# A change to a kernel

A Trainium2 kernel in raw Bass. Each change is traced through the code before it is run; then its result is given, and at the end why.

## The inputs

From the reference program:

~~~python
D_MODEL = 1024
BATCH = 1
SEQ = 1024
DEPTH = 1
CHUNK = 64
Q_BLOCK = 128
SB_HEADS = 8
SB_HEAD_DIM = 64
SB_WIDTH = SB_HEADS * SB_HEAD_DIM
HG_HEADS = 4
HG_HEAD_DIM = 128
HG_WIDTH = HG_HEADS * HG_HEAD_DIM
N_BRANCHES = 2
IN_COLS = 3 * SB_WIDTH + 4 * HG_WIDTH + N_BRANCHES * D_MODEL
N_EXPERTS = 64
TOP_K = 8
N_GROUPS = 8
TOPK_GROUPS = 4
EXPERT_DIM = 256
SHARED_DIM = 256
ROUTED_SCALE = 2.5
DISPATCH_BLOCK = 256
N_MOD = 6
EPS = 1e-6
kernel_name = 'chunk_causal_sb_hgrn2_moe_block'
_drawn_inputs = setup_inputs
def setup_inputs(seed: int = 0) -> dict:
    key = jax.random.key(seed)
    ks = jax.random.split(key, 22)
    f32 = jnp.float32
    L, D = DEPTH, D_MODEL
    def nrm(k, shape, scale):
        return jax.random.normal(k, shape, f32) * scale
    return {
        'x': nrm(ks[0], (BATCH, SEQ, D), 1.0),
        'c': nrm(ks[1], (BATCH, D), 1.0),
        'w_ada': nrm(ks[2], (L, D, N_MOD * D), 0.5 * D ** -0.5),
        'b_ada': nrm(ks[3], (L, N_MOD * D), 0.02),
        'norm1_g': 1.0 + nrm(ks[4], (L, D), 0.02),
        'w_in': nrm(ks[5], (L, D, IN_COLS), D ** -0.5),
        'sb_q_norm_g': 1.0 + nrm(ks[6], (L, SB_HEAD_DIM), 0.02),
        'sb_k_norm_g': 1.0 + nrm(ks[7], (L, SB_HEAD_DIM), 0.02),
        'hg_lb_logits': nrm(ks[8], (DEPTH + 1, HG_WIDTH), 0.1),
        'hg_norm_g': 1.0 + nrm(ks[9], (L, HG_HEAD_DIM), 0.02),
        'w_branch_sb': nrm(ks[10], (L, SB_WIDTH, D), SB_WIDTH ** -0.5),
        'w_branch_hg': nrm(ks[11], (L, HG_WIDTH, D), HG_WIDTH ** -0.5),
        'w_out': nrm(ks[12], (L, D, D), D ** -0.5),
        'norm2_g': 1.0 + nrm(ks[13], (L, D), 0.02),
        'w_router': nrm(ks[14], (L, D, N_EXPERTS), D ** -0.5),
        'router_bias': nrm(ks[15], (L, N_EXPERTS), 0.01),
        'w_e_gate': nrm(ks[16], (L, N_EXPERTS, D, EXPERT_DIM), D ** -0.5),
        'w_e_up': nrm(ks[17], (L, N_EXPERTS, D, EXPERT_DIM), D ** -0.5),
        'w_e_down': nrm(ks[18], (L, N_EXPERTS, EXPERT_DIM, D), EXPERT_DIM ** -0.5),
        'w_s_gate': nrm(ks[19], (L, D, SHARED_DIM), D ** -0.5),
        'w_s_up': nrm(ks[20], (L, D, SHARED_DIM), D ** -0.5),
        'w_s_down': nrm(ks[21], (L, SHARED_DIM, D), SHARED_DIM ** -0.5),
    }
def setup_inputs(seed=0):
    import zlib
    import numpy as np
    out = dict(_drawn_inputs(seed))
    spreads = {}
    factors = {'norm1_g': 4.263,
     'sb_q_norm_g': 23.255,
     'sb_k_norm_g': 25.587,
     'hg_lb_logits': 7.787,
     'hg_norm_g': 6.083,
     'norm2_g': 7.397,
     'router_bias': 5.227}
    for name, (base, spread) in spreads.items():
        noise = np.random.default_rng([zlib.crc32(name.encode()), seed]).standard_normal(out[name].shape)
        drawn = base * np.exp(spread * noise) if base else spread * noise
        out[name] = __import__('jax').numpy.asarray(drawn.astype(out[name].dtype))
    for name, factor in factors.items():
        out[name] = (out[name] * factor).astype(out[name].dtype)
    return out
~~~

## The kernel

This version passes the check below. Parts that the changes do not touch are left out, as marked.

~~~python
from contextlib import ExitStack
import concourse.bass as bass
import concourse.mybir as mybir
F32 = mybir.dt.float32
BF16 = mybir.dt.bfloat16
I32 = mybir.dt.int32
U32 = mybir.dt.uint32
ALU = mybir.AluOpType
ACT = mybir.ActivationFunctionType
AX = mybir.AxisListType.X
P = 128
BANK = 512
# ... lines 13 to 16 left out
def build_program(nc, x, c, w_ada, b_ada, norm1_g, w_in, sb_q_norm_g, sb_k_norm_g, hg_lb_logits,
                  hg_norm_g, w_branch_sb, w_branch_hg, w_out, norm2_g, w_router, router_bias,
                  w_e_gate, w_e_up, w_e_down, w_s_gate, w_s_up, w_s_down, out):
    T, D = x.shape[1], x.shape[2]
    KD = D // P
    TT = T // P
    SBW, HGW = w_branch_sb.shape[1], w_branch_hg.shape[1]
    DH = sb_q_norm_g.shape[1]
    HEADS_HG = HGW // P
    PAIRS = SBW // P
    CH = 64
    NCH = T // CH
    NE, _, FE = w_e_gate.shape[1:]
# ... lines 30 to 40 left out
    with ctx:
        def sb(name, shape, dt=F32):
            return ctx.enter_context(nc.sbuf_tensor(name, shape, dt))
        def sem(name):
            return ctx.enter_context(nc.semaphore(name))
        arena = sb("arena", [P, 49152])
        def part(off, *shape):
            n = 1
            for s in shape:
                n *= s
            flat = arena[:, off:off + n]
            if len(shape) == 1:
                return flat
            names = "abcd"[:len(shape)]
            kw = {names[i]: shape[i] for i in range(1, len(shape))}
            return flat.rearrange(f"p ({' '.join(names)}) -> p {' '.join(names)}", **kw)
# ... lines 57 to 63 stand in the diff
        vtok, itok = tok_out["v"], tok_out["i"]
        chunk_w = [part(A_W + 1024 * r, KD, P) for r in range(4)]
        hgb = [{nm: part(A_HG + 6144 * b + 1024 * i, T) for i, nm in
                enumerate(("qs", "ks", "qg", "kl", "ktok", "sg"))} for b in range(2)]
        o_sb, o_hg = part(A_O, PAIRS, T), part(A_O + 4096, HEADS_HG, T)
        states = part(A_O, NCH, P)
        sc_hg = part(A_O + 2048, BANK)
        o_raw = part(A_O + 2560, T)
        a_e = [part(A_HG + 512 * r, BANK) for r in range(2)]
        a_nlk = [part(A_HG + 1024 + 512 * r, BANK) for r in range(4)]
        a_lb = [part(A_HG + 3072 + 512 * r, BANK) for r in range(4)]
        a_p = [part(A_HG + 5120 + 512 * r, BANK) for r in range(4)]
# ... lines 76 to 89 left out
        h2T = part(A_O, KD, T)
# ... lines 91 to 95 left out
        r_sco, r_cho, r_cm, r_mask, r_gate, r_m8, r_sl, r_x = r_
# ... lines 97 to 106 left out
        ident, later, before, ones, blk = (sb(n, [P, P]) for n in ("ident", "later", "before", "ones", "blk"))
        causal = sb("causal", [P, CH])
        scanm = sb("scanm", [P, NCH, CH], BF16)
        tmp = sb("tmp", [P, 2 * T])
        T1, T2 = tmp[:, 0:T], tmp[:, T:2 * T]
        sqx = sb("sqx", [P, BANK])
        sq_t = [part(A_O + 3584, BANK), sqx[:, :]]
        run = [[tmp[:, (2 * hh + b) * BANK:(2 * hh + b + 1) * BANK] for b in range(2)] for hh in range(2)]
        padtab = sqx[:, 0:2 * P].rearrange("p (i c) -> p i c", c=2)
        c_col, sc_col, g1_col = (sb(n, [P, KD]) for n in ("c_col", "sc_col", "g1_col"))
        bcol = sb("bcol", [P, 2, KD])
        sh1, s1 = sb("sh1", [P, KD]), sb("s1", [P, KD])
        gq, gk, gn = (sb(n, [P, 1]) for n in ("gq", "gk", "gn"))
        lbl, lbx = sb("lbl", [P, 2, HEADS_HG]), sb("lbx", [P, 4, HEADS_HG])
        ss, rsq, rst = sb("ss", [P, 2 * TT]), sb("rsq", [P, 2 * TT]), sb("rst", [P, 1])
        eps_c = sb("eps_c", [P, 3])
        decay2 = sb("decay2", [P, 2, NCH])
# ... lines 124 to 137 stand in the diff
        zrow = part(A_HG + 10240, D)
        ps = [ctx.enter_context(nc.psum_tensor(f"ps{b}", [P, BANK], F32)) for b in range(8)]
        h2_d = nc.dram_tensor("h2_rows", (T, D), F32, kind="Internal").ap()
        tab_d = nc.dram_tensor("slot_table", (P * SLOT_TILES, 2), F32, kind="Internal").ap()
        filled = sem("bank_filled")
        act_evac, dve_evac = sem("act_evac"), sem("dve_evac")
        act_chain, dve_chain, pool_chain = sem("act_chain"), sem("dve_chain"), sem("pool_chain")
# ... lines 145 to 151 stand in the diff
        x_sq, xn_ready = sem("x_sq"), sem("xn_ready")
        mod1_ready = sem("mod1_ready")
        row_guess, guess = sem("row_rsqrt_guess"), sem("rsqrt_guess")
# ... lines 155 to 160 left out
        p_ready, p_masked = sem("p_ready"), sem("p_masked")
# ... lines 162 to 168 left out
        h2_out = [sem(f"h2_out{r}") for r in range(2)]
        wr_in, ws_in = sem("wr_in"), sem("ws_in")
# ... lines 171 to 175 left out
        ew_in = [[sem(f"ew_in{b}_{i}") for i in range(3)] for b in range(2)]
# ... lines 177 to 183 left out
        y_ps, y_sb = sem("y_in_psum"), sem("y_in_sbuf")
        y_out = [sem(f"y_out{b}") for b in range(2)]
        jobs, where = [], {}
# ... lines 187 to 231 stand in the diff
            for g in range(2):
                for q, j in enumerate(range(4 * g + 3, -1, -1)):
                    for hh in range(2):
                        steps.append((hp, g, j, hh, q, max(0, P * (j - 4 * g)), j >= 4 * g))
        NS = len(steps)
        turn_last = [m for m, s in enumerate(steps) if s[2] == 0 and s[3] == 1]
        n_diag = [0]
        for s in steps:
            n_diag.append(n_diag[-1] + s[6])
        for m in range(-LAG_S, NS + LAG_O):
            if m + LAG_S < NS:
                job("z", m + LAG_S)
            if 0 <= m < NS:
                job("s", m)
            if m >= LAG_O and m - LAG_O < NS:
                job("o", m - LAG_O)
                hp, g, j, hh, *_ = steps[m - LAG_O]
                if j == 0 and hh == 1:
                    job("a2", 2 * hp + g)
        for dc in range(KD):
# ... lines 252 to 272 stand in the diff
        def emptier(j):
            k = j[0]
            if k == "tr1":
                return "A" if j[1] % 2 else "V"
            if k == "pt":
                return "A" if j[2] % 2 else "V"
            if k == "mg":
                return "A" if j[1] in ("gs", "gh") else "V"
            if k == "o":
                return ""
            return "A" if k in ("pj", "oh", "tr2", "rt", "sg") else "V"
# ... lines 284 to 298 left out
        def wait_emptied(eng, n):
            if emptier(jobs[n]) == "A":
                eng.wait_ge(act_evac, a_count[n + 1])
            else:
                eng.wait_ge(dve_evac, v_count[n + 1])
        def wait_filled(eng, *j):
            eng.wait_ge(filled, where[j] + 1)
# ... lines 306 to 311 left out
        def _(sp):
            def small(dst, src):
                sp.dma_start(dst, src).then_inc(small_in, 16)
            with nc.allow_non_contiguous_dma(reason="small per-channel parameters"):
                small(c_col[:, :], c[0].rearrange("(p k) -> p k", k=KD))
                small(g1_col[:, :], norm1_g[0].rearrange("(p k) -> p k", k=KD))
                small(bcol[:, :, :], b_ada[0, 0:2 * D].rearrange("(m p k) -> p m k", m=2, k=KD))
                for hh in range(2):
                    small(gq[DH * hh:DH * hh + DH, :], sb_q_norm_g[0].rearrange("(p o) -> p o", o=1))
                    small(gk[DH * hh:DH * hh + DH, :], sb_k_norm_g[0].rearrange("(p o) -> p o", o=1))
                small(gn[:, :], hg_norm_g[0].rearrange("(p o) -> p o", o=1))
                for l in range(2):
# ... lines 324 to 332 stand in the diff
            for n, (kind, cc) in enumerate(chunks):
                if n >= 4:
                    wait_filled(sp, "pj", *chunks[n - 4], 1)
                c0 = col[kind] + P * cc
                sp.dma_start(chunk_w[n % 4], w_in_v[:, :, c0:c0 + P]).then_inc(chunk_in[n % 4], 16)
            sp.wait_ge(hg_done, HEADS_HG)
            sp.dma_start(part(A_HG + 8192, 4 * D), b_ada[0:1, 2 * D:6 * D].to_broadcast([P, 4 * D])
                         ).then_inc(bada_in, 16)
            for b in range(8):
                if b == 0:
                    wait_filled(sp, "pj", *chunks[-1], 1)
                else:
                    wait_filled(sp, "a2", b - 1)
                c0 = 2 * D + BANK * b
                sp.dma_start(a2_w, w_ada[0].rearrange("(p k) n -> p k n", k=KD)[:, :, c0:c0 + BANK]
                             ).then_inc(a2_in, 16)
            wait_filled(sp, "o", NS - 1)
            sp.dma_start(wo, w_out[0].rearrange("(k p) n -> p k n", p=P)).then_inc(wo_in, 16)
            wait_filled(sp, "a2", 7)
# ... lines 352 to 357 stand in the diff
                w = mg_w[dc % 2]
                for kind in ("gs", "gh"):
                    c0 = col[kind] + P * dc
                    sp.dma_start(w[kind], w_in_v[:, :, c0:c0 + P]).then_inc(mg_in[dc % 2], 16)
# ... lines 362 to 368 left out
            for src, o in ((w_s_gate, 0), (w_s_up, FE)):
                sp.dma_start(ws_gu[:, :, o:o + FE], src[0].rearrange("(p k) n -> p k n", k=KD)).then_inc(ws_in, 16)
            sp.dma_start(ws_d, w_s_down[0].rearrange("(k p) n -> p k n", p=P)).then_inc(ws_in, 16)
# ... lines 372 to 380 stand in the diff
            e_view = {0: w_e_gate[0].rearrange("e (p k) n -> p e k n", k=KD),
                      1: w_e_up[0].rearrange("e (p k) n -> p e k n", k=KD),
                      2: w_e_down[0].rearrange("e (p k) n -> p e k n", k=2)}
            def load_expert(i, b, gate_up_read=None, down_read=None):
                e = sp.value_load(eid_i[0:1, bass.ds(i, 1)], min_val=0, max_val=NE - 1)
                need = sp.value_load(need_i[0:1, bass.ds(i, 1)], min_val=0, max_val=1)
# ... lines 387 to 409 left out
        def _(pe):
            def mm(o, l, r, start, stop, skip=False):
                return pe.matmul(o, l, r, start=start, stop=stop, skip_group_check=skip)
            pe.wait_ge(const_ready, 1)
            for n, j in enumerate(jobs):
                kind = j[0]
                if slot_of[n] >= RING:
# ... lines 417 to 429 stand in the diff
                    for q in range(4):
                        last = pe.transpose(pb[:, P * q:P * q + P], xt[:, 4 * half + q, k:D:KD], ident[:, :])
                elif kind == "pt":
# ... lines 433 to 438 stand in the diff
                        last = mm(pb[:, :], hT[:, k, P * t:P * t + P], tok_w[which][:, k, :], k == 0, k == KD - 1)
                elif kind == "pj":
                    _, which, cc, half = j
                    ci = chunk_at[which, cc]
                    pe.wait_ge(chunk_in[ci % 4], 16 * (ci // 4 + 1))
                    for k in range(KD):
                        last = mm(pb[:, :], chunk_w[ci % 4][:, k, :], hT[:, k, BANK * half:BANK * (half + 1)],
                                  k == 0, k == KD - 1)
                elif kind == "qn":
                    _, which, cc, half = j
                    wait_emptied(pe, where["pj", which, cc, half])
                    last = mm(pb[:, :], blk[:, :], sq_t[half], True, True)
                elif kind == "ktr":
                    _, h, q4 = j
                    pe.wait_ge(hg_v, 6 * (h + 1))
                    for q in range(4):
                        c0 = P * (4 * q4 + q)
                        last = pe.transpose(pb[:, P * q:P * q + P], hgb[h % 2]["kl"][:, c0:c0 + P], ident[:, :])
                elif kind == "sc":
                    h = j[1]
                    for ch in range(NCH):
                        p0, c0 = CH * (ch % 2), CH * (ch // 2)
                        last = mm(pb[p0:p0 + CH, c0:c0 + CH], hgb[h % 2]["ks"][:, CH * ch:CH * ch + CH],
                                  hgb[h % 2]["qs"][:, CH * ch:CH * ch + CH], True, True)
                elif kind == "kv":
                    _, h, g4 = j
                    if g4 == 0:
                        wait_emptied(pe, where["ktr", h, 1])
                        wait_emptied(pe, where["pt", "i", TT - 1])
                    for q in range(4):
# ... lines 469 to 472 left out
                        last = mm(pb[:, P * q:P * q + P], hgb[h % 2]["ktok"][p0:p0 + CH, P * t:P * t + P],
                                  itok[p0:p0 + CH, t, P * h:P * h + P], True, True)
                elif kind == "oh":
                    _, h, parity = j
                    wait_emptied(pe, where["sc", h])
# ... lines 478 to 498 left out
                elif kind == "s":
# ... lines 500 to 503 left out
                    if q:
                        r0 = c0 + P if diag else 0
                        pe.wait_ge(run_ready, m - 1)
                        last = mm(pb[:, r0:BANK], ones[:, :], run[hh][q % 2][:, r0:BANK], False, True, True)
                elif kind == "o":
                    m = j[1]
                    hp, g, jb, hh, q, c0, diag = steps[m]
# ... lines 511 to 513 left out
                    pe.wait_ge(p_ready, m + 1)
                    if diag:
                        pe.wait_ge(p_masked, n_diag[m + 1])
                    if m == 0:
                        wait_emptied(pe, where["pt", "v", TT - 1])
                        wait_emptied(pe, where["pt", "v", TT - 2])
                    p0, h = DH * hh, 2 * hp + hh
                    last = mm(ps[6 + turn % 2][p0:p0 + DH, c0:BANK], vtok[:, jb, DH * h:DH * h + DH],
                              a_p[m % 4][:, c0:BANK], q == 0, jb == 0, True)
                elif kind == "a2":
# ... lines 524 to 526 left out
                    for k in range(KD):
                        last = mm(pb[:, :], scb[:, k, :], a2_w[:, k, :], k == 0, k == KD - 1)
                elif kind == "mg":
                    _, which, dc, half = j
# ... lines 531 to 535 left out
                    else:
                        src, nk = (o_sb if which == "bs" else o_hg), PAIRS
                        pe.wait_ge(o_evac, 2 * PAIRS)
                    for k in range(nk):
                        last = mm(pb[:, :], w[:, k, :], src[:, k, BANK * half:BANK * half + BANK], k == 0, k == nk - 1)
                elif kind == "out":
                    _, t, half = j
# ... lines 543 to 545 left out
                    for k in range(KD):
                        last = mm(pb[:, :], mT[:, k, P * t:P * t + P], wo[:, k, BANK * half:BANK * half + BANK],
                                  k == 0, k == KD - 1)
                elif kind == "tr2":
                    _, t, kh = j
                    pe.wait_ge(h2_ready, t + 1)
# ... lines 552 to 563 stand in the diff
                    c0 = P * f + (FE if kind == "su" else 0)
                    for k in range(KD):
                        last = mm(pb[:, :], ws_gu[:, k, c0:c0 + P], h2T[:, k, BANK * half:BANK * half + BANK],
                                  k == 0, k == KD - 1)
                elif kind == "pos":
                    pe.wait_ge(mask_ready, 1)
                    for t in range(TT):
                        last = mm(pb[:, NE * t:NE * t + NE], before[:, :], r_mask[:, t, :], True, t == 0)
                        if t:
                            last = mm(pb[:, NE * t:NE * t + NE], ones[:, :], r_pm[:, t, :], False, True)
                elif kind == "cnt":
                    last = mm(pb[:, 0:NE], ones[:, :], r_pm[:, TT, :], True, True)
                elif kind == "eid":
                    pe.wait_ge(eid_ready, 1)
                    last = mm(pb[0:1, 0:P], eidc[:, :], ident[:, :], True, True)
                elif kind == "sd":
                    _, t, half = j
                    wait_emptied(pe, where["su", 1, 1])
                    for f in range(2):
                        last = mm(pb[:, :], a_sh[:, f, P * t:P * t + P], ws_d[:, f, BANK * half:BANK * half + BANK],
                                  f == 0, f == 1)
                last.then_inc(filled, 1)
            def turn_rows(i, b, first=False):
# ... lines 587 to 589 left out
                for kh in range(2):
                    for q in range(4):
                        last = pe.transpose(ps[kh][:, P * q:P * q + P], xg[b][:, 4 * kh + q:D:KD], ident[:, :])
                    last.then_inc(xt_ps, 1)
            def gate_up(i, b):
# ... lines 595 to 597 left out
                for k in range(KD):
                    last = mm(ps[2 + b][:, :], xgT[b][:, k, :], e_gu[b][:, k, :], k == 0, k == KD - 1)
                last.then_inc(gu_ps, 1)
            def turn_act(i, b):
                pe.wait_ge(act_sb, i + 1)
                for k in range(2):
                    last = pe.transpose(ps[4][:, P * k:P * k + P], e_a[b][:, k:FE:2], ident[:, :])
# ... lines 605 to 637 left out
        def _(act):
            chain = [0]
            def step(ins):
                chain[0] += 1
                ins.then_inc(act_chain, 1)
                act.wait_ge(act_chain, chain[0])
            tables = [None]
            def A(out_, in_, func, **kw):
                if func in (ACT.Ln, ACT.Exp):
                    if tables[0] != "ln_exp":
                        act.preload_act_table_set("natural_log_exp_and_others")
                    tables[0] = "ln_exp"
                elif func not in (ACT.Square, ACT.Identity, ACT.Abs):
                    tables[0] = func
                return act.activation(out_, in_, func, **kw)
# ... lines 653 to 659 left out
            A(sc_col[:, :], c_col[:, :], ACT.Silu).then_inc(silu_c, 1)
            act.wait_ge(lb_diff, 1)
            A(lbx[:, 1:3, :], lbx[:, 1:3, :], ACT.Exp).then_inc(lb_exp, 1)
            for t in range(TT):
                act.wait_ge(x_in[t], 16)
                A(hT[:, t, :], xt[:, t, :], ACT.Square, accum_out=ss[:, t:t + 1]).then_inc(x_sq, 1)
# ... lines 666 to 671 left out
            for n, j in enumerate(jobs):
# ... lines 673 to 677 left out
                if kind == "tr1" and mine:
                    _, k, half = j
                    act.wait_ge(mod1_ready, 1)
                    act.wait_ge(x_sq, TT)
                    A(hT[:, k, BANK * half:BANK * half + BANK], pb[:, :], ACT.Identity, bias=sh1[:, k:k + 1],
                      scale=s1[:, k:k + 1]).then_inc(act_evac, 1)
                elif kind == "pt" and mine:
                    act.copy(tok_out[j[1]][:, j[2], :], pb[:, :]).then_inc(act_evac, 1)
                elif kind == "pj":
                    _, which, cc, half = j
                    hb = hgb[cc % 2]
                    sl = slice(BANK * half, BANK * half + BANK)
# ... lines 690 to 696 stand in the diff
                        A(hb["qs"][:, sl], pb[:, :], ACT.Silu).then_inc(act_evac, 1)
                    elif which == "g":
                        A(hb["sg"][:, sl], pb[:, :], ACT.Silu).then_inc(act_evac, 1)
                        if half == 1:
                            v0 = 6 * cc
                            act.wait_ge(hg_v, v0 + 1)
                            hg_step(A(T1, hb["ks"], ACT.Ln))
                            act.wait_ge(hg_v, v0 + 3)
                            hg_step(A(hb["ks"], T2, ACT.Exp, scale=-1.0))
                            hg_step(A(T1, T2, ACT.Exp))
# ... lines 707 to 709 left out
                    else:
# ... lines 711 to 717 left out
                        act.copy(dst[:, cc, sl], pb[:, :]).then_inc(act_evac, 1)
# ... lines 719 to 725 left out
                elif kind == "oh":
                    _, h, half = j
# ... lines 728 to 731 left out
                    act.copy(o_raw[:, sl], pb[:, :]).then_inc(act_evac, 1)
                elif kind == "z":
                    m = j[1]
                    c0 = steps[m][5]
                    e = a_e[m % 2][:, c0:BANK]
                    act.wait_ge(filled, n + 1)
                    if m == 0:
                        act.wait_ge(hg_done, HEADS_HG)
                    if m >= 2:
                        act.wait_ge(dve_evac, v_count[where["z", m - 2] + 1])
                    step(A(e, pb[:, c0:BANK], ACT.Abs))
                    step(A(e, e, ACT.Exp, scale=-1.0))
                    A(e, e, ACT.Ln, bias=1.0).then_inc(l_ready, 1)
                elif kind == "s":
                    m = j[1]
                    c0 = steps[m][5]
# ... lines 748 to 750 left out
                    A(a_p[m % 4][:, c0:BANK], a_lb[m % 4][:, c0:BANK], ACT.Exp).then_inc(p_ready, 1)
                elif kind == "a2":
                    turn = j[1]
                    if turn == 0:
                        act.wait_ge(hg_done, HEADS_HG)
# ... lines 756 to 758 left out
                elif kind == "mg" and mine:
                    _, which, dc, half = j
# ... lines 761 to 763 left out
                    A(mg_t[u % 2][which == "gh"], pb[:, :], ACT.Sigmoid).then_inc(act_evac, 1)
                elif kind == "out":
                    _, t, half = j
                    if half == 1:
                        act.wait_ge(x2_ready, 2 * t + 2)
                        A(T1, x2[:, t, :], ACT.Square, accum_out=ss[:, TT + t:TT + t + 1]).then_inc(x2_sq, 1)
                        act.wait_ge(x2_sq, t + 1)
                        row_rsqrt(TT + t)
                elif kind == "tr2":
                    _, t, kh = j
# ... lines 774 to 782 stand in the diff
            def silu(i, b, reuse):
                act.wait_ge(gu_ps, i + 1)
                if reuse:
                    act.wait_ge(act_sb, i - 1)
                A(e_s[b], ps[2 + b][:, 0:FE], ACT.Silu).then_inc(silu_sb, 1)
# ... lines 788 to 808 left out
        def _(dve):
            chain = [0]
            def step(ins):
                chain[0] += 1
                ins.then_inc(dve_chain, 1)
                dve.wait_ge(dve_chain, chain[0])
# ... lines 815 to 839 left out
            def hg_elementwise(h):
# ... lines 841 to 843 left out
                for kind in ("f", "q", "g"):
                    wait_emptied(dve, where["pj", kind, h, 1])
# ... lines 846 to 850 left out
                dve.tensor_tensor_scan(b["qg"], scanm[:, :, :].rearrange("p n c -> p (n c)"), T1, 0.0,
                                       ALU.mult, ALU.add).then_inc(hg_v, 1)
# ... lines 853 to 875 left out
            def second_norm(t):
                rs, row = rsq[:, TT + t:TT + t + 1], h2row[t % 2]
                dve.wait_ge(row_guess, TT + t + 1)
                step(refine(rs, ss[:, TT + t:TT + t + 1], D * EPS, rst[:, :]))
                if t >= 2:
                    wait_filled(dve, "tr2", t - 2, 1)
                    dve.wait_ge(h2_out[t % 2], 16 * (t // 2))
                step(dve.scalar_tensor_tensor(row, x2[:, t, :], rs, scale2b, ALU.mult, ALU.mult))
# ... lines 884 to 889 stand in the diff
                step(V(r_cho, r_sco, bc(biasb.unsqueeze(1), [P, TT, NE]), ALU.add))
                fan([dve.max(out=r_m8[:, t, GE * g:GE * g + GE], in_=r_cho[:, t, GE * g:GE * g + GE])
                     for t in range(TT) for g in range(NG)])
                m8 = r_m8.rearrange("p t (g k) -> p t g k", k=8)
                gsc, rank, pen = rsm[:, 0, :], rsm[:, 1, :], rsm[:, 2, :]
                g3 = gsc.rearrange("p (t g) -> p t g", g=NG)
                step(V(g3, m8[:, :, :, 0], m8[:, :, :, 1], ALU.add))
                gi, gj = bc(g3.unsqueeze(3), [P, TT, NG, NG]), bc(g3.unsqueeze(2), [P, TT, NG, NG])
                fan([V(four(r_x), gj, gi, ALU.is_gt), V(four(r_cm), gj, gi, ALU.is_equal)])
                step(V(four(r_cm), four(r_cm), bc(jlt[:, :, :].unsqueeze(1), [P, TT, NG, NG]), ALU.mult))
                step(V(r_x, r_x, r_cm, ALU.add))
                step(dve.tensor_reduce(rank, r_x.rearrange("p t (i j) -> p (t i) j", j=NG), AX, ALU.add))
                step(dve.tensor_scalar(rank, rank, float(TOPG), None, ALU.is_lt))
                step(dve.tensor_scalar(pen, rank, -1.0, 1.0e30, ALU.add, ALU.mult))
                groups = lambda ap: ap.rearrange("p t (g k) -> p (t g) k", k=GE)
                step(V(groups(r_cm), groups(r_cho), bc(rank.unsqueeze(2), [P, TT * NG, GE]), ALU.mult))
                step(V(groups(r_cm), groups(r_cm), bc(pen.unsqueeze(2), [P, TT * NG, GE]), ALU.add))
                v8 = rsm[:, 3, :]
                fan([dve.max(out=v8[:, TOPK * t:TOPK * t + TOPK], in_=r_cm[:, t, :]) for t in range(TT)])
                fan([dve.match_replace(out=r_x[:, t, :], in_to_replace=v8[:, TOPK * t:TOPK * t + TOPK],
                                       in_values=r_cm[:, t, :], imm_value=-2.0e30) for t in range(TT)])
                step(dve.tensor_scalar(r_mask, r_x, -1.5e30, None, ALU.is_lt))
                step(dve.tensor_copy(r_pm[:, 1, :], r_mask[:, 0, :]))
                for t in range(1, TT):
                    ins = V(r_pm[:, t + 1, :], r_pm[:, t, :], r_mask[:, t, :], ALU.add)
                    if t < TT - 1:
                        step(ins)
                    else:
                        ins.then_inc(mask_ready, 1)
                step(V(r_gate, r_mask, r_sco, ALU.mult))
                total = rsm[:, 4, 0:TT]
                step(dve.tensor_reduce(total, r_gate, AX, ALU.add))
                step(dve.reciprocal(total, total))
                step(dve.scalar_tensor_tensor(r_gate, r_gate, SCALE_R, bc(total.unsqueeze(2), [P, TT, NE]),
                                              ALU.mult, ALU.mult))
            def slots(n, pb):
                ni, nf, tend, base = rsm[:, 5, :].bitcast(I32), rsm[:, 6, :], rsm[:, 7, :], rsm[:, 8, :]
                dve.tensor_scalar(ni, pb[:, 0:NE], float(P - 1), None, ALU.add).then_inc(dve_evac, 1)
# ... lines 928 to 932 left out
                dve.tensor_reduce(eidc[:, :], base, AX, ALU.add).then_inc(eid_ready, 1)
# ... lines 934 to 950 left out
                V(rowi.bitcast(I32), lo, si, ALU.bitwise_or).then_inc(pay_ready, 1)
            def expert_table(n, pb):
                dve.tensor_scalar(eid_i[0:1, :], pb[0:1, 0:P], float(NE - 1), None, ALU.min).then_inc(dve_evac, 1)
                wait_emptied(dve, n)
                step(dve.memset(need_i[0:1, 0:2], 1))
                V(need_i[0:1, 2:P], eid_i[0:1, 2:P], eid_i[0:1, 0:P - 2], ALU.not_equal).then_inc(eidtab_ready, 1)
            for n, j in enumerate(jobs):
                kind = j[0]
                mine = emptier(j) == "V"
                pb = bank(n)
# ... lines 961 to 974 stand in the diff
                                      sh1[:, k:k + 1], ALU.mult, ALU.add).then_inc(dve_evac, 1)
                elif kind == "pt" and mine:
                    dve.tensor_copy(tok_out[j[1]][:, j[2], :], pb[:, :]).then_inc(dve_evac, 1)
                elif kind == "pj":
                    if j[1] == "g" and j[3] == 1:
                        hg_elementwise(j[2])
                elif kind == "qn":
                    _, which, cc, half = j
                    src = (qT if which == "sq" else kT)[:, cc, BANK * half:BANK * half + BANK]
                    r = sq_t[half]
                    dve.wait_ge(guess, guess_no[n] + 1)
                    refine(r, pb[:, :], DH * EPS, T2[:, 0:BANK]).then_inc(dve_evac, 1)
                    wait_emptied(dve, n)
                    dve.scalar_tensor_tensor(src, src, (gq if which == "sq" else gk)[:, 0:1], r, ALU.mult, ALU.mult
                                             ).then_inc(qk_ready, 1)
                elif kind == "ktr":
                    _, h, q4 = j
                    dve.tensor_copy(hgb[h % 2]["ktok"][:, BANK * q4:BANK * q4 + BANK], pb[:, :]).then_inc(dve_evac, 1)
                elif kind == "sc":
# ... lines 994 to 997 left out
                    dve.tensor_scalar(sc_hg, pb[:, :], BIG, -BIG, ALU.min, ALU.max).then_inc(dve_evac, 1)
# ... lines 999 to 1002 left out
                elif kind == "kv":
                    _, h, g4 = j
# ... lines 1005 to 1017 left out
                elif kind == "on":
                    _, h, half = j
# ... lines 1020 to 1033 left out
                elif kind == "z":
                    m = j[1]
                    hp, g, jb, hh, q, c0, diag = steps[m]
# ... lines 1037 to 1048 left out
                    dve.scalar_tensor_tensor(lb, pb[:, c0:BANK], 0.0, e, ALU.min, ALU.subtract).then_inc(dve_evac, 1)
                elif kind == "s":
                    m = j[1]
                    c0 = steps[m][5]
                    lb = a_lb[m % 4][:, c0:BANK]
                    wait_emptied(dve, where["z", m])
                    dve.tensor_tensor(lb, lb, pb[:, c0:BANK], ALU.subtract).then_inc(dve_evac, 1)
                elif kind == "a2":
# ... lines 1057 to 1059 left out
                    dve.tensor_tensor(dst, pb[:, :], dst, ALU.add).then_inc(dve_evac, 1)
                elif kind == "mg" and mine:
                    _, which, dc, half = j
                    u = 2 * dc + half
                    t_ = mg_t[u % 2][which == "bh"]
                    wait_emptied(dve, where["mg", "gh" if which == "bh" else "gs", dc, half])
                    dve.tensor_tensor(t_, t_, pb[:, :], ALU.mult).then_inc(dve_evac, 1)
                elif kind == "out":
                    _, t, half = j
                    u = 2 * t + half
                    if u == 0:
                        wait_emptied(dve, where["a2", 7])
                        dve.wait_ge(g2_in, 16)
                        step(dve.scalar_tensor_tensor(scale2b, scale2b, 1.0, g2b, ALU.add, ALU.mult))
                        step(dve.tensor_scalar(scale2b, scale2b, float(D) ** 0.5, None, ALU.mult))
                    if u >= 2:
                        dve.wait_ge(x2_ready, u - 1)
                    dve.tensor_tensor(out_t[u % 2], pb[:, :], gate1b[:, BANK * half:BANK * half + BANK], ALU.mult
                                      ).then_inc(dve_evac, 1)
                    if half == 1 and t >= 1:
                        second_norm(t - 1)
# ... lines 1081 to 1087 stand in the diff
                    wait_emptied(dve, where["sg", f, half])
                    dve.tensor_tensor(a, a, pb[:, :], ALU.mult).then_inc(dve_evac, 1)
                elif kind == "pos":
                    dve.tensor_copy(r_cm, pb[:, :].rearrange("p (t e) -> p t e", e=NE)).then_inc(dve_evac, 1)
                elif kind == "cnt":
                    slots(n, pb)
                elif kind == "eid":
                    expert_table(n, pb)
                elif kind == "sd":
                    _, t, half = j
# ... lines 1098 to 1100 left out
                    dve.tensor_tensor(t_, pb[:, :], gate2b[:, BANK * half:BANK * half + BANK], ALU.mult
                                      ).then_inc(dve_evac, 1)
                    wait_emptied(dve, n)
                    dve.tensor_tensor(xs, xs, t_, ALU.add).then_inc(acc_half, 1)
            dve.wait_ge(tab_in, 16)
            dve.tensor_copy(tabi, tab[:, :, 0]).then_inc(tabi_ready, 1)
# ... lines 1107 to 1141 left out
        def _(pool):
            chain = [0]
            def step(ins):
                chain[0] += 1
                ins.then_inc(pool_chain, 1)
                pool.wait_ge(pool_chain, chain[0])
# ... lines 1148 to 1178 left out
            for n, j in enumerate(jobs):
                kind = j[0]
                if kind == "s":
                    m = j[1]
                    hp, g, jb, hh, q, c0, diag = steps[m]
                    if m == 0:
                        pool.wait_ge(hg_done, HEADS_HG)
# ... lines 1186 to 1197 left out
                    a0 = c0 + P if diag else 0
                    if diag:
                        ins = pool.tensor_copy(nxt[:, c0:a0], nlk[:, c0:a0])
                        if q:
                            step(ins)
                        else:
                            ins.then_inc(run_ready, 1)
# ... lines 1205 to 1214 stand in the diff
                    wait_emptied(pool, n)
                    pool.tensor_tensor(mT[:, dc, BANK * half:BANK * half + BANK], mg_t[u % 2][0], mg_t[u % 2][1],
                                       ALU.add).then_inc(merged, 1)
                elif kind == "out":
                    _, t, half = j
# ... lines 1220 to 1224 left out
                    pool.tensor_tensor(xs, xs, out_t[u % 2], ALU.add).then_inc(x2_ready, 1)
# ... lines 1226 to 1233 left out
            pool.dma_start(tab, tab_d.rearrange("(p i) c -> p i c", p=P)).then_inc(tab_in, 16)
# ... lines 1235 to 1239 left out
            for r in range(2):
                pool.wait_ge(h2_out[r], 16 * (TT // 2))
            nstaged = [0]
            def gather(i, b, col_ap, count):
                pool.tensor_copy(gat_idx[b], col_ap).then_inc(staged, 1)
                pool.wait_ge(staged, count)
# ... lines 1246 to 1279 left out
def kernel(**inputs):
# ... lines 1281 to 1286 left out
    for name in _INS:
        a = _np.ascontiguousarray(inputs[name])
        arrays[f"in_{name}"] = a
        args.append(nc.dram_tensor(f"in_{name}", a.shape, _mybir.dt.from_np(a.dtype), kind="ExternalInput").ap())
    _, t, d = inputs["x"].shape
    args.append(nc.dram_tensor("out_rows", (t + 128, d), _mybir.dt.float32, kind="ExternalOutput").ap())
# ... lines 1293 to 1295 left out
~~~

## The check

Each version is built for the chip and then run in the instruction-level simulator with its race detector on. The run must end, and the outputs must be finite and agree with the reference within bounds. A version can fail by a data race, a semaphore race, a deadlock, NaN or inf, wrong values, a read of memory that it has not written, or a refusal by the build. The simulator fills memory that was never written with NaN and refuses most reads of bytes that still belong to an earlier tile.

## Change 1, to the kernel above

~~~diff
--- before.py
+++ after.py
@@ -57,7 +57,7 @@
         A_HT, A_O, A_QK, A_VI, A_HG, A_W = 0, 8192, 16384, 24576, 32768, 45056
         hT = part(A_HT, KD, T)
         xt = part(A_O, TT, D)
-        ada_w = [part(A_HG, KD, D), part(A_VI, KD, D)]
+        ada_w = [part(A_HG + 4096 * q, KD, BANK) if q < 3 else part(A_VI, KD, BANK) for q in range(4)]
         qT, kT = part(A_QK, PAIRS, T), part(A_QK + 4096, PAIRS, T)
         tok_w = {"i": part(A_QK, KD, BANK), "v": part(A_QK + 4096, KD, BANK)}
         tok_out = {"v": part(A_VI, TT, BANK), "i": part(A_VI + 4096, TT, BANK)}
@@ -124,14 +124,14 @@
         tokid, piota = sb("tokid", [P, TT]), sb("piota", [P, 1])
         jlt = sb("jlt", [P, NG, NG], BF16)
         eidc = sb("eidc", [P, 1])
-        wr = part(A_HG + 8192, KD, NE)
-        biasb = part(A_HG + 8704, NE)
-        tab = part(A_O, P, 2)
-        tabi = part(A_O + 256, P).bitcast(I32)
-        eid_i = part(A_O + 384, P).bitcast(I32)
-        need_i = part(A_O + 512, P).bitcast(I32)
-        gat_idx = [part(A_O + 640 + b, 1).bitcast(I32) for b in range(2)]
-        sca_idx = [part(A_O + 642 + b, 1).bitcast(I32) for b in range(2)]
+        biasb = T2[:, 0:NE]
+        wr = T2[:, BANK:BANK + KD * NE].rearrange("p (k n) -> p k n", k=KD)
+        tab = tmp[:, 0:2 * P].rearrange("p (i c) -> p i c", c=2)
+        tabi = tmp[:, 256:256 + P].bitcast(I32)
+        eid_i = tmp[:, 384:384 + P].bitcast(I32)
+        need_i = tmp[:, 512:512 + P].bitcast(I32)
+        gat_idx = [tmp[:, 640 + b:641 + b].bitcast(I32) for b in range(2)]
+        sca_idx = [tmp[:, 642 + b:643 + b].bitcast(I32) for b in range(2)]
         rsm = part(A_HG + 9216, 16, NE)
         pay, rowi = part(A_HG + 9216 + 12 * NE, NE, 2), rsm[:, 14, :].bitcast(U32)
         s8 = rsm[:, 11, :]
@@ -145,7 +145,7 @@
         const_ready = sem("const_ready")
         small_in = sem("small_in")
         x_in = [sem(f"x_in{t}") for t in range(TT)]
-        ada_in = [sem(f"ada_in{m}") for m in range(2)]
+        ada_in = [sem(f"ada_in{q}") for q in range(4)]
         tokw_in = {k: sem(f"tokw_in_{k}") for k in ("i", "v")}
         chunk_in = [sem(f"chunk_in{r}") for r in range(4)]
         silu_c = sem("silu_c")
@@ -187,45 +187,57 @@
         def job(*j):
             where[j] = len(jobs)
             jobs.append(j)
-        for m in range(2):
-            job("ada", m)
+        for q in range(4):
+            job("ada", q)
+        job("cols")
         for half in range(2):
             for k in range(KD):
                 job("tr1", k, half)
-        for kind in ("i", "v"):
-            for t in range(TT):
-                job("pt", kind, t)
-        chunks = []
-        def proj(kind, cc):
-            chunks.append((kind, cc))
-            for half in range(2):
-                job("pj", kind, cc, half)
-                if kind in ("sq", "sk"):
-                    pend.append(("qn", kind, cc, half))
-                    if len(pend) > 1:
-                        job(*pend.pop(0))
-        pend = []
-        def hgmm(h):
+        for t in range(TT):
+            job("pt", "i", t)
+        chunks, pend = [], []
+        def proj(kind, cc, half):
+            if half == 0:
+                chunks.append((kind, cc))
+            job("pj", kind, cc, half)
+            if kind in ("sq", "sk"):
+                pend.append(("qn", kind, cc, half))
+                if len(pend) > 1:
+                    job(*pend.pop(0))
+        spare = [("pt", "v", t) for t in range(TT)] + [(kind, cc, half) for kind in ("sq", "sk")
+                                                       for cc in range(PAIRS) for half in range(2)]
+        def fill(count):
+            for _ in range(count):
+                if spare:
+                    f = spare.pop(0)
+                    if f[0] == "pt":
+                        job(*f)
+                    else:
+                        proj(*f)
+        def hgmm(h, after_kv, after_oh, after_on):
             for q4 in range(2):
                 job("ktr", h, q4)
+            fill(1)
             job("sc", h)
             for g4 in range(4):
                 job("kv", h, g4)
+            fill(after_kv)
             for half in range(2):
                 job("oh", h, half)
+            fill(after_oh)
             for half in range(2):
                 job("on", h, half)
+            fill(after_on)
         for h in range(HEADS_HG):
-            for kind in ("f", "q", "g"):
-                proj(kind, h)
+            for kind in ("f", "q"):
+                for half in range(2):
+                    proj(kind, h, half)
             if h >= 1:
-                hgmm(h - 1)
-        for cc in range(PAIRS):
-            proj("sq", cc)
-        job(*pend.pop(0))
-        hgmm(HEADS_HG - 1)
-        for cc in range(PAIRS):
-            proj("sk", cc)
+                hgmm(h - 1, 2, 1, 1)
+            for half in range(2):
+                proj("g", h, half)
+        fill(3)
+        hgmm(HEADS_HG - 1, 2, 1, len(spare))
         job(*pend.pop(0))
         steps = []
         for hp in range(PAIRS):
@@ -252,21 +264,22 @@
             for half in range(2):
                 for kind in ("gs", "gh", "bs", "bh"):
                     job("mg", kind, dc, half)
-        for t in range(TT + 2):
+        for t in range(TT + 3):
             if t < TT:
                 for half in range(2):
                     job("out", t, half)
-            if t >= 2:
+            if t >= 3:
+                job("rt", t - 3)
+            if 2 <= t < TT + 2:
                 for kh in range(2):
                     job("tr2", t - 2, kh)
-        job("rt")
-        for f in range(2):
-            for half in range(2):
-                job("sg", f, half)
-                job("su", f, half)
-        job("pos")
-        job("cnt")
-        job("eid")
+        shared = [(kind, f, half) for f in range(2) for half in range(2) for kind in ("sg", "su")]
+        for n, j in enumerate(shared):
+            job(*j)
+            if n == 2:
+                job("pos")
+                job("cnt")
+                job("eid")
         for t in range(TT):
             for half in range(2):
                 job("sd", t, half)
@@ -324,9 +337,9 @@
                     small(lbl[:, l, :], hg_lb_logits[l].rearrange("(h p) -> p h", p=P))
             for t in range(TT):
                 sp.dma_start(xt[:, t, :], x[0, P * t:P * t + P, :]).then_inc(x_in[t], 16)
-            for m in range(2):
-                sp.dma_start(ada_w[m], w_ada[0].rearrange("(p k) n -> p k n", k=KD)[:, :, m * D:(m + 1) * D]
-                             ).then_inc(ada_in[m], 16)
+            for q in range(4):
+                sp.dma_start(ada_w[q], w_ada[0].rearrange("(p k) n -> p k n", k=KD)[:, :, q * BANK:(q + 1) * BANK]
+                             ).then_inc(ada_in[q], 16)
             w_in_v = w_in[0].rearrange("(p k) n -> p k n", k=KD)
             for kind in ("i", "v"):
                 sp.dma_start(tok_w[kind], w_in_v[:, :, col[kind]:col[kind] + BANK]).then_inc(tokw_in[kind], 16)
@@ -352,6 +365,8 @@
             sp.dma_start(g2b, norm2_g[0:1, :].to_broadcast([P, D])).then_inc(g2_in, 16)
             sp.wait_ge(p_ready, NS)
             sp.wait_ge(run_ready, NS)
+            sp.dma_start(wr, w_router[0].rearrange("(p k) n -> p k n", k=KD)).then_inc(wr_in, 16)
+            sp.dma_start(biasb, router_bias[0:1, :].to_broadcast([P, NE])).then_inc(wr_in, 16)
             for dc in range(KD):
                 if dc >= 2:
                     wait_filled(sp, "mg", "bh", dc - 2, 1)
@@ -372,9 +387,6 @@
             for t in range(TT):
                 sp.wait_ge(h2_ready, t + 1)
                 sp.dma_start(h2_d[P * t:P * t + P, :], h2row[t % 2]).then_inc(h2_out[t % 2], 16)
-            wait_filled(sp, "out", TT - 1, 1)
-            sp.dma_start(wr, w_router[0].rearrange("(p k) n -> p k n", k=KD)).then_inc(wr_in, 16)
-            sp.dma_start(biasb, router_bias[0:1, :].to_broadcast([P, NE])).then_inc(wr_in, 16)
             sp.wait_ge(zero_ready, 1)
             sp.dma_start(out[T:T + P, :], zrow).then_inc(acc_out, 16)
             sp.wait_ge(eidtab_ready, 1)
@@ -417,13 +429,17 @@
                     wait_emptied(pe, ring_jobs[slot_of[n] - RING])
                 pb = bank(n)
                 if kind == "ada":
-                    m = j[1]
+                    q = j[1]
                     pe.wait_ge(silu_c, 1)
-                    pe.wait_ge(ada_in[m], 16)
-                    for jj in range(KD):
+                    pe.wait_ge(ada_in[q], 16)
+                    for k in range(KD):
+                        last = mm(pb[0:1, :], sc_col[:, k:k + 1], ada_w[q][:, k, :], k == 0, k == KD - 1)
+                elif kind == "cols":
+                    wait_emptied(pe, where["ada", 3])
+                    for m in range(2):
                         for k in range(KD):
-                            last = mm(pb[:, jj:jj + 1], ada_w[m][:, k, jj:D:KD], sc_col[:, k:k + 1],
-                                      k == 0, k == KD - 1)
+                            last = mm(pb[:, KD * m + k:KD * m + k + 1], tmp[0:1, D * m + k:D * (m + 1):KD],
+                                      ones[0:1, 0:1], True, True)
                 elif kind == "tr1":
                     _, k, half = j
                     pe.wait_ge(xn_ready, 4 * half + 4)
@@ -433,6 +449,7 @@
                     _, which, t = j
                     if t == 0:
                         pe.wait_ge(tokw_in[which], 16)
+                    if t == 0 and which == "i":
                         wait_emptied(pe, where["tr1", KD - 1, 1])
                         wait_emptied(pe, where["tr1", KD - 2, 1])
                     for k in range(KD):
@@ -552,12 +569,11 @@
                     for q in range(4):
                         last = pe.transpose(pb[:, P * q:P * q + P], h2row[t % 2][:, 4 * kh + q:D:KD], ident[:, :])
                 elif kind == "rt":
+                    t = j[1]
                     pe.wait_ge(wr_in, 32)
-                    wait_emptied(pe, where["tr2", TT - 1, 1])
-                    for t in range(TT):
-                        for k in range(KD):
-                            last = mm(pb[:, NE * t:NE * t + NE], h2T[:, k, P * t:P * t + P], wr[:, k, :],
-                                      k == 0, k == KD - 1)
+                    wait_emptied(pe, where["tr2", t, 1])
+                    for k in range(KD):
+                        last = mm(pb[:, 0:NE], h2T[:, k, P * t:P * t + P], wr[:, k, :], k == 0, k == KD - 1)
                 elif kind in ("sg", "su"):
                     _, f, half = j
                     pe.wait_ge(ws_in, 48)
@@ -690,7 +706,7 @@
                     if which == "f" and half == 0 and cc >= 2:
                         act.wait_ge(hg_done, cc - 1)
                     if which == "f" and half == 0 and cc < 2:
-                        wait_filled(act, "ada", 1)
+                        wait_filled(act, "ada", 3)
                     if which == "f":
                         A(hb["ks"][:, sl], pb[:, :], ACT.Tanh, scale=0.5).then_inc(act_evac, 1)
                     elif which == "q":
@@ -774,9 +790,7 @@
                     act.copy(h2T[:, 4 * kh:4 * kh + 4, P * t:P * t + P],
                              pb[:, :].rearrange("p (k t) -> p k t", k=4)).then_inc(act_evac, 1)
                 elif kind == "rt":
-                    act.wait_ge(h2_out[0], 16 * (TT // 2))
-                    act.wait_ge(h2_out[1], 16 * (TT // 2))
-                    A(part(A_W, TT * NE), pb[:, :], ACT.Exp, scale=-1.0).then_inc(act_evac, 1)
+                    A(r_sco[:, j[1], :], pb[:, 0:NE], ACT.Exp, scale=-1.0).then_inc(act_evac, 1)
                 elif kind == "sg":
                     _, f, half = j
                     A(a_sh[:, f, BANK * half:BANK * half + BANK], pb[:, :], ACT.Silu).then_inc(act_evac, 1)
@@ -884,6 +898,8 @@
                 V(row, row, shift2b, ALU.add).then_inc(h2_ready, 1)
             def routing(n):
                 wait_emptied(dve, n)
+                for r in range(2):
+                    dve.wait_ge(h2_out[r], 16 * (TT // 2))
                 dve.wait_ge(wr_in, 32)
                 step(dve.tensor_scalar(r_sco, r_sco, 1.0, None, ALU.add))
                 step(dve.reciprocal(r_sco, r_sco))
@@ -961,14 +977,14 @@
                 if mine and kind != "z":
                     dve.wait_ge(filled, n + 1)
                 if kind == "ada":
-                    if j[1] == 0:
-                        dve.tensor_tensor(sh1[:, :], pb[:, 0:KD], bcol[:, 0, :], ALU.add).then_inc(dve_evac, 1)
-                    else:
-                        dve.scalar_tensor_tensor(s1[:, :], pb[:, 0:KD], 1.0, bcol[:, 1, :], ALU.add, ALU.add
-                                                 ).then_inc(dve_evac, 1)
-                        wait_emptied(dve, n)
-                        dve.tensor_tensor(s1[:, :], s1[:, :], g1_col[:, :], ALU.mult).then_inc(mod1_ready, 1)
-                        dve.wait_ge(mod1_ready, 1)
+                    dve.tensor_copy(tmp[0:1, BANK * j[1]:BANK * (j[1] + 1)], pb[0:1, :]).then_inc(dve_evac, 1)
+                elif kind == "cols":
+                    step(dve.tensor_tensor(sh1[:, :], pb[:, 0:KD], bcol[:, 0, :], ALU.add))
+                    dve.scalar_tensor_tensor(s1[:, :], pb[:, KD:2 * KD], 1.0, bcol[:, 1, :], ALU.add, ALU.add
+                                             ).then_inc(dve_evac, 1)
+                    wait_emptied(dve, n)
+                    dve.tensor_tensor(s1[:, :], s1[:, :], g1_col[:, :], ALU.mult).then_inc(mod1_ready, 1)
+                    dve.wait_ge(mod1_ready, 1)
                 elif kind == "tr1" and mine:
                     _, k, half = j
                     dve.tensor_scalar(hT[:, k, BANK * half:BANK * half + BANK], pb[:, :], s1[:, k:k + 1],
@@ -1081,7 +1097,8 @@
                     if half == 1 and t == TT - 1:
                         second_norm(t)
                 elif kind == "rt":
-                    routing(n)
+                    if j[1] == TT - 1:
+                        routing(n)
                 elif kind == "su":
                     _, f, half = j
                     a = a_sh[:, f, BANK * half:BANK * half + BANK]
@@ -1205,10 +1222,11 @@
                     if q:
                         pool.tensor_tensor(nxt[:, a0:BANK], now[:, a0:BANK], nlk[:, a0:BANK], ALU.add
                                            ).then_inc(run_ready, 1)
-                    if diag:
-                        pool.wait_ge(p_ready, m + 1)
-                        d = a_p[m % 4][:, c0:c0 + P]
-                        pool.tensor_tensor(d, d, before[:, :], ALU.mult).then_inc(p_masked, 1)
+                    for mm_ in ([m - 1] if m else []) + ([m] if m == NS - 1 else []):
+                        if steps[mm_][6]:
+                            pool.wait_ge(p_ready, mm_ + 1)
+                            d = a_p[mm_ % 4][:, steps[mm_][5]:steps[mm_][5] + P]
+                            pool.tensor_tensor(d, d, before[:, :], ALU.mult).then_inc(p_masked, 1)
                 elif kind == "mg" and j[1] == "bh":
                     _, which, dc, half = j
                     u = 2 * dc + half
~~~

### Trace

**1. The diff, hunk by hunk.**
- `ada_w`: four [P, 8, 512] pieces, at A_HG+0, +4096, +8192 and at A_VI.
- `wr` and `biasb` move into T2; `tab`, `tabi`, `eid_i`, `need_i` and the index columns move into `tmp[:, 0:644]`.
- `ada_in`: four semaphores.
- Jobs: four `ada`, a new `cols`, `pt v` and `sq`/`sk` spread among the `hgmm` jobs, and `g` after `hgmm(h-1)`.
- Tail jobs: `rt` per token tile; `pos`, `cnt`, `eid` after the third shared job.
- SP: quarter loads of `w_ada`; `wr` and `biasb` loaded before the `mg` weights; the wait on `out` removed.
- PE: row-form `ada`, then `cols`, a narrower first wait for `pt`, and per-tile `rt`.
- ACT: `f` waits on `ada 3`; `rt` writes `r_sco[:, t, :]` and loses the `h2_out` waits, which DVE `routing` gains.
- DVE: row copies into `tmp`, `cols` arithmetic, routing only at the last `rt`.
- Pool: masking of `a_p` lags one step.

**2. Modulation shapes.** `sc_col[:, k:k+1]` is [128,1] and `ada_w[q][:, k, :]` is [128,512], so `pb[0:1, :]` is one full fp32 bank row, accumulated over k=0..7. DVE copies quarter q to `tmp[0:1, 512q:512q+512]`. In `cols`, m=0, k=0 reads columns 0, 8, ..., 1016, which is 128 values; m=1, k=7 reads 1031, ..., 2047. Against `ones[0:1, 0:1]` each gives a [128,1] column at `8m+k`. Channel 8p+k lands on partition p, matching `"(p k) -> p k"`. Each product is a single start=True matmul. Clearing the bank's bits leaves earlier columns' data alone, as the Trainium skill's PSUM page says, and nothing accumulates afterwards.

**3. Modulation ordering.** Does PE read `tmp` before the copies end? `wait_emptied(pe, where["ada", 3])` covers all four DVE counts. `cols` has emptier "V" and makes exactly one `dve_evac` increment. `sh1` is finished by `step`, `s1` by `wait_emptied(dve, n)`, and `mod1_ready` follows. Constants are covered by `const_ready`.

**4. Bytes under `ada_w`.** The first three pieces end at A_HG+12288 = 45056 = A_W, so `chunk_w` is untouched. The fourth covers A_VI..+4096, which `vtok` later occupies. The first `pt v` result comes after `cols` on PE, hence after all `ada` reads. The writes of `hgb` wait on `wait_filled(act, "ada", 3)`.

**5. Projection order.** `fill` takes 1+2+1+1 = 5 per head. `hgmm(0)` gets pt v0..4. `hgmm(1)` gets v5, v6, v7, sq(0,0), sq(0,1). `hgmm(2)` gets sq(1,0) to sq(3,0). `fill(3)` gives sq(3,1), sk(0,0), sk(0,1). `hgmm(3)` takes 4 and then the last 2. All 24 are emitted, and one pending `qn` remains for the final pop.
Does `sk` overwrite `tok_w["v"]` at A_QK+4096 early? All eight `pt v` precede every `sk`, and `kT` is written only after the `sk` matmul fills. Matmuls complete in program order by the Trainium skill's TensorE page.

**6. Chunk ring.** `chunks` is appended at half 0, so a split chunk such as sq3 stays live across g3. SP loads n after half 1 of chunk n-4. Between sq(3,0) and sq(3,1) only g3 enters, so at most two chunks are needed together and no cycle forms. `chunks[-1]` is sk3, the last projection, so the `a2_w` load still follows all of them.

**7. Heads.** `f` of head 2 waits for `hg_done` 1, and `hgmm(0)` is emitted before it. `ktr` of h waits for `hg_v` 6(h+1), raised at `g` h, which precedes `hgmm(h)`. `kv` waits for `ktr 1` on DVE and for `pt i 7` on ACT, covering both parities. No deadlock appears.

**8. Scratch now interleaved.** Could a `qn` and a head's `on` share scratch? `sq_t[0]` is A_O+3584..4096, beyond `states` (2048), `sc_hg` (to 2560) and `o_raw` (to 3584). In `hgmm(1)`, pj sq(0,0) lies between `oh` and `on`. The square buffer used by `oh`/`on` is in omitted code, so this cannot be decided here. The `refine` scratch T2 is a DVE buffer; the hidden end of `hg_elementwise` decides its handover from ACT.

**9. Late masking.** At pool step m, the run update is issued before step m-1 is masked with `p_ready >= m`. `o(m-1)` needs that mask. With LAG_O at least 1, `s(m)` is emitted before `o(m-1)`; LAG_O is not printed. A step's run publication does not wait for its own exponential, so PE's `run_ready >= m-1` can be met. The last two steps have j=0 and g=1, so neither is diagonal and nothing is lost at NS-1.

**10. Early `wr` load.** `run` occupies all of `tmp`. Can DMA write T2 while it is used? `p_ready >= NS` means every `s` bank was consumed, so PE's reads ended; `run_ready >= NS` ends the pool's writes. Afterwards ACT's `A(T1, x2..., ACT.Square...)` touches columns 0..1023 only, while `biasb` is 1024..1087 and `wr` 1536..2047. PE waits for `wr_in` 32. The placements of `mg_t` and `out_t` are omitted.

**11. Per-tile router.** In iteration t, `rt(t-3)` comes before `tr2(t-2)`, and its own `tr2(t-3,1)` was emitted one iteration earlier. The range reaches 10, giving rt 0..7 and tr2 0..7. ACT writes 64 columns per tile; `routing` at rt 7 waits for `act_evac`, so all 512 values exist.

**12. The removed `h2_out` waits.** Does ACT's early `r_sco` write meet live `h2row` bytes? The old code wrote `part(A_W, TT * NE)` after both streams finished. Now rt 0 runs while later rows are produced. `g2b` is loaded after the last `a2`, read once at u == 0, and would leave a dead area, but addresses of `r_`, `h2row`, `out_t` and `g2b` are omitted. DVE, which writes the other routing buffers, gains the waits, so only the first 512 columns are at issue. No printed line proves an overlap.

**13. Early `eid`.** PE runs sg00, su00, sg01, pos, cnt, eid, then su01. With tables at A_O, `expert_table` would overwrite `h2T`; `eid_i` is now `tmp[384:512]` and `need_i` `tmp[512:640]`. The last T1 Square precedes `second_norm(7)` and routing. `eidtab_ready` can now precede su11; the buffers and further waits of the expert loads are omitted. DVE order is routing, su00, pos, cnt, eid, su01, the same as PE, so nothing is circular.

**14. Forecast.** No printed line gives a definite fault: shapes, counts, rings and the visible overlays agree. The riskiest new access is ACT's unguarded `r_sco` write during the `h2row` stream, followed by `sq` squares between `oh` and `on`; both rest on omitted placements. For the printed accesses the most delicate is the T2 load, closed by `sp.wait_ge(p_ready, NS)` and `sp.wait_ge(run_ready, NS)`. A pass is expected, with a data race the main alternative.

Verdict before the run: it passes the check (chance of passing: 66 in 100).

### Result

The version passed the check.

## Why change 1 passed

A near version failed with a data race:

~~~text
RaceCondition: Single-core race (core 0)
WRITE(arena) without proper synchronization with prior op READ(arena) which is PE instruction #1994, but this WRITE is only synchronized with PE instructions through #1977.
Prior Instruction I-3431 :  PE Matmult wait:S[ws_in]>=48 out=[dt.float32@ps5_set:[[512, 128], [1, 512]]] in=[dt.float32@arena_set+8192:[[49152, 128], [1, 512]], dt.float32@arena_set+33152:[[49152, 128], [1, 128]]] start_tensor_calc=True stop_tensor_calc=False tile_size=(128, 128) tile_position=(0, 0) 
[cut]
~~~

From that version to this one:

~~~diff
--- before.py
+++ after.py
@@ -127,10 +127,10 @@
         biasb = T2[:, 0:NE]
         wr = T2[:, BANK:BANK + KD * NE].rearrange("p (k n) -> p k n", k=KD)
-        tab = part(A_O, P, 2)
-        tabi = part(A_O + 256, P).bitcast(I32)
-        eid_i = part(A_O + 384, P).bitcast(I32)
-        need_i = part(A_O + 512, P).bitcast(I32)
-        gat_idx = [part(A_O + 640 + b, 1).bitcast(I32) for b in range(2)]
-        sca_idx = [part(A_O + 642 + b, 1).bitcast(I32) for b in range(2)]
+        tab = tmp[:, 0:2 * P].rearrange("p (i c) -> p i c", c=2)
+        tabi = tmp[:, 256:256 + P].bitcast(I32)
+        eid_i = tmp[:, 384:384 + P].bitcast(I32)
+        need_i = tmp[:, 512:512 + P].bitcast(I32)
+        gat_idx = [tmp[:, 640 + b:641 + b].bitcast(I32) for b in range(2)]
+        sca_idx = [tmp[:, 642 + b:643 + b].bitcast(I32) for b in range(2)]
         rsm = part(A_HG + 9216, 16, NE)
         pay, rowi = part(A_HG + 9216 + 12 * NE, NE, 2), rsm[:, 14, :].bitcast(U32)
~~~

The break could most easily come where `job("eid")` moved ahead of `su`(0,1) and the four f = 1 shared jobs. `expert_table` waits only for the `eid` fill, so its writes may run while those jobs still read all of `h2T = part(A_O, KD, T)`.

The line that keeps this right is `eid_i = tmp[:, 384:384 + P].bitcast(I32)`, with its neighbours. The tables leave `h2T`, and `wr` and `biasb` begin at `tmp` columns 1536 and 1024, beyond the last index column, 643. The last `A(T1, ...)` Square feeds `second_norm(7)` ahead of routing.

The near version kept `eid_i` at A_O+384. The message's prior op reads arena+8192, 512 columns, with weights at 33152 = A_HG+384 and `start_tensor_calc=True`. That is `su`(1,0), k = 0, if `ws_gu`, whose placement is left out, starts at A_HG. From #1977, eight matmuls of `su`(0,1) and eight of `sg`(1,0) lead to #1994, so #1977 fits the `eid` matmul. The writer is likely the `eid_i` store; the message does not name it.

The kernel before the change also had A_O tables, but there `eid` followed every `sg` and `su`, so its fill ordered those reads. The deciding rule is the order that the code's waits give; the race detector reports where it is missing.

On a chip. No chip run of this version is shown, and a pass in the simulator leaves that open.

The trace in hindsight. The forecast was right. Step 13 decided it: "With tables at A_O, `expert_table` would overwrite `h2T`" is the near version's fault. It puts the last T1 Square before routing. Step 14 then ranked `r_sco` and the `sq` squares as riskier and did not name this place.

No step states a falsehood. Recounted: 24 spare jobs, `rt` 0 to 7, `tmp` columns 1024 and 1536, and the 45056 boundary.

Steps 8, 9, 10, 12 and 13 rested on left-out lines: `on` scratch, `LAG_O`, `mg_t` and `out_t` placement, `h2row` and `r_sco` placement, expert loads. The pass settles for the simulator that none of these raced in that run; the addresses stay unprinted.

To carry over. When a job is moved earlier, list the reads that its fill used to order and check every buffer written after that fill against them; a scratch table laid over a still-live operand must move too, or its writer must wait for those reads.
